# A change to a kernel

A Trainium2 kernel in Tile. Each change is traced through the code before it is run; then its result is given, and at the end why.

## The inputs

From the reference program:

~~~python
D_MODEL = 1024
BATCH = 1
SEQ = 1024
DEPTH = 2
N_MIXERS = 2
RMS_EPS = 1e-6
ROPE_THETA = 10000.0
Q_BLOCK = 128
MAX_POS_OFFSET = 4096
DA_HEADS = 8
DA_QK_DIM = 64
DA_V_DIM = 2 * DA_QK_DIM
DA_WIDTH = DA_HEADS * DA_V_DIM
MLA_HEADS = 8
MLA_Q_LORA = 384
MLA_KV_LORA = 256
MLA_NOPE = 128
MLA_ROPE = 64
MLA_V = 128
MLA_WIDTH = MLA_HEADS * MLA_V
MLA_IN = MLA_Q_LORA + MLA_KV_LORA + MLA_ROPE + MLA_WIDTH
DEPTH_2 = 1
HEAD_DIM = 64
A_GROUPS = 4
A_WIDTH = A_GROUPS * HEAD_DIM
CHUNK = 128
B_HEADS = 6
B_WIDTH = B_HEADS * HEAD_DIM
DIL_PAIRS = ((128, 1), (512, 4), (2048, 16))
C_HEADS_PER_GROUP = 2
C_GROUPS = len(DIL_PAIRS)
C_HEADS = C_GROUPS * C_HEADS_PER_GROUP
C_WIDTH = C_HEADS * HEAD_DIM
C_DILATIONS = tuple(d for (w, d) in DIL_PAIRS for _ in range(C_HEADS_PER_GROUP))
N_OFFSETS = DIL_PAIRS[0][0] // DIL_PAIRS[0][1] + 1
MIX_WIDTH = A_WIDTH + B_WIDTH + C_WIDTH
IN_WIDTH = 2 * A_WIDTH + 3 * B_WIDTH + 3 * C_WIDTH
D_FF = 2816
CONV_WIDTH = 3
EPS = 1e-6
def setup_inputs(seed=0):
    out = dict(first_inputs(seed))
    for name, value in second_inputs(seed + 1).items():
        if name != "x":
            out[name + "_2"] = value
    return out
def setup_inputs(seed=0):
    import zlib
    import numpy as np
    out = dict(_drawn_inputs(seed))
    spreads = {}
    factors = {'norm_g0': 5.215,
     'lam_q1': 125.824,
     'lam_k1': 64.0,
     'lam_q2': 8.0,
     'lam_k2': 8.0,
     'subln_g': 5.964,
     'ada_b1': 4.129,
     'norm_g1': 8.0,
     'q_a_norm_g': 8.0,
     'kv_a_norm_g': 8.0,
     'g_sgu_2': 5.542,
     'conv_b_2': 4.265,
     'b_sp_2': 2.851}
    for name, (base, spread) in spreads.items():
        noise = np.random.default_rng([zlib.crc32(name.encode()), seed]).standard_normal(out[name].shape)
        drawn = base * np.exp(spread * noise) if base else spread * noise
        out[name] = __import__('jax').numpy.asarray(drawn.astype(out[name].dtype))
    for name, factor in factors.items():
        out[name] = (out[name] * factor).astype(out[name].dtype)
    return out
~~~

## The kernel

This version passes the check below. Parts that the changes do not touch are left out, as marked.

~~~python
import math
from contextlib import ExitStack
from itertools import chain
import concourse.bass as bass
import concourse.tile as tile
from concourse import mybir
from concourse.masks import make_identity
F32 = mybir.dt.float32
F32R = mybir.dt.float32r
I32 = mybir.dt.int32
AF = mybir.ActivationFunctionType
ALU = mybir.AluOpType
AX = mybir.AxisListType.X
PSUM = bass.MemoryType.PSUM
DRAM = bass.MemoryType.DRAM
S = 1024
D = 1024
EPS = 1e-6
BIG = 1e30
ZMAX = 41.0
HP_A = 10
MSH = ()
LAG = 2
GATE = 4
EARLY = 3
EARLY_D = 3
LEAD_C = 4
HP_M = 40
HP_C = 40
HP_B = 20
ROPE_INV = [10000.0 ** (-i / 32.0) for i in range(32)]
CAPS = (
    dict(h4=20, kk=5, qq=5, ab=2, pt=12, e=6, v=3, z=3, wr=5, wh=3, wl=3, tb=3, t2=4, tf=3),
    dict(h4=18, kk=4, qq=6, ab=3, pt=12, e=6, v=3, z=3, wr=4, wh=3, wl=3, tb=3, t2=2, tf=4),
    dict(h4=18, kk=5, qq=4, ab=3, pt=8, e=5, v=4, z=3, wr=4, wh=3, wl=3, tb=2, t2=4, tf=4),
    dict(h4=28, kk=5, qq=4, ab=4, pt=24, e=4, v=4, z=4, wr=3, wh=8, wl=2, tb=3, t2=2, tf=4),
)
COLS = 488
def alternate(a, b):
    for _ in a:
        next(b, None)
        yield
    yield from b
def drain(g):
    for _ in g:
        pass
def ahead(tc, gen, offset):
    if not offset:
        yield from gen
        return
    while True:
        with tc.high_priority(offset):
            x = next(gen, drain)
        if x is drain:
            return
        yield x
def some(g, n):
    for _ in range(n):
        if next(g, drain) is drain:
            return
        yield
def merge(main, fill, lead=0):
    for _ in range(lead):
        next(fill, None)
    for _ in main:
        next(fill, None)
    drain(fill)
def pace(main, total, early, fill, n):
    w = done = 0
    for x in main:
        w += x or 1
        if next(early, 0) == 0:
            while done < n * w / total:
                next(fill, None)
                done += 1
    drain(early)
    drain(fill)
class Engine:
    def __init__(self, net, engine):
        self.net, self.engine = net, engine
    def __getattr__(self, name):
        f = getattr(self.engine, name)
        def call(*args, **kw):
            ins = f(*args, **kw)
            return self.net.tc.keep_in_program_order(ins) if self.net.pin else ins
        return call
class Engines:
    def __init__(self, net, nc):
        self.tensor, self.vector, self.scalar = Engine(net, nc.tensor), Engine(net, nc.vector), Engine(net, nc.scalar)
        self.gpsimd, self.sync = Engine(net, nc.gpsimd), Engine(net, nc.sync)
class Net:
    def __init__(self, ctx, tc, a):
        self.tc, self.a = tc, a
        self.pin = False
        self.nc = Engines(self, tc.nc)
        self.pools = [
            {t: ctx.enter_context(tc.tile_pool(name=f"p{i}_{t}", bufs=n)) for t, n in caps.items()}
            for i, caps in enumerate(CAPS)]
        self.phase = 0
        self.loads = {}
        cst = ctx.enter_context(tc.tile_pool(name="cst", bufs=1))
        self.cf = cst.tile([128, COLS], F32, tag="cf", name="cf")
        self.cr = cst.tile([128, 3, 128], F32R, tag="cr", name="cr")
        self.where, self.used, self.turn = {}, [0, 0], {}
        self.ps_s = ctx.enter_context(tc.tile_pool(name="ps_s", bufs=2, space=PSUM))
        self.ps_m = ctx.enter_context(tc.tile_pool(name="ps_m", bufs=4, space=PSUM))
        self.ps_t = ctx.enter_context(tc.tile_pool(name="ps_t", bufs=2, space=PSUM))
        self.ps_u = ctx.enter_context(tc.tile_pool(name="ps_u", bufs=2, space=PSUM))
        self.dr = ctx.enter_context(tc.tile_pool(name="dr", bufs=1, space=DRAM))
        self.n = 0
        self.mod = {}
    def load(self, tag, shape, dt=F32):
        n = self.loads.get((self.phase, tag), 0)
        self.loads[self.phase, tag] = n + 1
        t = self.t(tag, shape, dt)
        if self.phase and n < CAPS[self.phase][tag]:
            first = t[:, 0:1]
            while len(first.shape) > 2:
                first = first[:, :, 0]
            self.nc.gpsimd.tensor_copy(first, self.sign)
        return t
    def t(self, tag, shape, dt=F32):
        self.n += 1
        t = self.pools[self.phase][tag].tile([128, 1024], dt, tag=f"{tag}{self.phase}", name=f"{tag}_{self.n}")
        dims = "abcd"[:len(shape) - 1]
        t = t[:, 0:math.prod(shape[1:])]
        return t.rearrange(f"p ({' '.join(dims)}) -> p {' '.join(dims)}", **dict(zip(dims, shape[1:])))
    def pm(self, shape=(128, 512)):
        self.n += 1
        return self.ps_m.tile(list(shape), F32, tag="m", name=f"m_{self.n}")
    def pt(self, shape=(128, 512)):
        self.n += 1
        return self.ps_t.tile(list(shape), F32, tag="t", name=f"t_{self.n}")
    def pu(self, shape=(128, 512)):
        self.n += 1
        return self.ps_u.tile(list(shape), F32, tag="u", name=f"u_{self.n}")
    def pS(self, shape=(128, 1024)):
        self.n += 1
        return self.ps_s.tile(list(shape), F32, tag="s", name=f"s_{self.n}")
    def c(self, shape, name, dt=F32):
        r = dt == F32R
        n = 1 if r else shape[1]
        if name not in self.where:
            self.where[name] = self.used[r]
            self.used[r] += n
        o = self.where[name]
        return self.cr[:, o] if r else self.cf[:, o:o + n]
    def small(self, cols, tag):
        w, n = {"nm": (1, 3), "sum": (2, 4), "lse": (16, 2), "ld": (16, 1), "al": (16, 2), "ss": (8, 2)}[tag]
        self.turn[tag] = (self.turn.get(tag, -1) + 1) % n
        return self.c([128, w], f"{tag}{self.turn[tag]}")[:, 0:cols]
    def scratch(self, shape, name):
        return self.dr.tile(shape, F32, tag=name, name=name)
    def lo(self, lo, src, hi, eng=None):
        (eng or self.nc.vector).tensor_sub(lo, src, hi.bitcast(F32))
    def wblock(self, src, k, m, lo_eng=None):
        return self.wload([src], k, m, lo_eng)
    def wload(self, srcs, k, m, lo_eng=None):
        nc = self.nc
        hi, lo = self.t("wh", [128, k, m], F32R), self.t("wl", [128, k, m], F32R)
        mm = m // len(srcs)
        raw = self.load("wr", [128, k, m])
        for i, src in enumerate(srcs):
            nc.sync.dma_start(raw[:, :, i * mm:(i + 1) * mm], src.rearrange("(k p) m -> p k m", p=128))
        nc.scalar.copy(hi, raw)
        self.lo(lo, raw, hi, lo_eng or nc.gpsimd)
        return [(hi[:, i], lo[:, i]) for i in range(k)]
    def mm3(self, out, ws, rs, start=True, stop=True):
        n, last = 0, 3 * len(ws) - 1
        for (wh, wl), (rh, rl) in zip(ws, rs):
            for l, r in ((wh, rh), (wh, rl), (wl, rh)):
                self.nc.tensor.matmul(out, l, r, start=start and n == 0, stop=stop and n == last)
                n += 1
# ... lines 174 to 191 left out
    def columns(self, tile_name, width, names):
        self.turn_rows(tile_name, width, *self.load_rows(names), self.pm((128, 128)))
# ... lines 194 to 211 left out
    def turn_rows(self, tile_name, width, rows, off, where, ps):
        nc = self.nc
        nc.tensor.transpose(ps[:, 0:off], rows[0:off], self.ident[0:off, 0:off])
        cols = self.c([128, width], tile_name)
        nc.vector.tensor_copy(cols[:, 0:off], ps[:, 0:off])
        for nme, (o, j) in where.items():
            self.col[nme] = cols[:, o:o + j]
    def mask_tile(self, name, op, pattern, mult):
        nc = self.nc
        m = self.t("t2", [128, 128])
        nc.gpsimd.memset(m, 0.0)
        nc.gpsimd.affine_select(m, m, pattern, op, -BIG, base=0, channel_multiplier=mult)
        out = self.c([128, 128], name, F32R)
        nc.scalar.copy(out, m)
        return out
# ... lines 227 to 256 left out
    def scale_tables(self, f):
        for t in self.tabs:
            self.nc.gpsimd.tensor_scalar_mul(t[0:64], t[0:64], f)
    def sigmoid(self, sg, z, src):
        nc = self.nc
        nc.scalar.activation(sg, src, AF.Abs)
        nc.scalar.activation(sg, sg, AF.Exp, scale=-1.0)
        nc.scalar.activation(sg, sg, AF.Ln, bias=1.0)
        nc.vector.scalar_tensor_tensor(sg, z, 0.0, sg, ALU.min, ALU.subtract)
        nc.scalar.activation(sg, sg, AF.Exp)
    def silu_small(self, src, n, name):
        nc = self.nc
        out = self.c([128, n], name)
        t = self.small(n, "ss")
        self.sigmoid(t, src, src)
        nc.vector.tensor_mul(out, src, t)
        return out
# ... lines 274 to 300 left out
    def sum_cols(self, acc, out):
        nc = self.nc
        for c0 in range(0, 8, 4):
            ps = self.pm((128, 4, 128))
            for j in range(4):
                nc.tensor.transpose(ps[:, j], acc[:, (c0 + j) * 128:(c0 + j + 1) * 128], self.ident)
            nc.vector.reduce_sum(out[:, c0:c0 + 4], ps, axis=AX)
# ... lines 308 to 331 left out
    def scale_col(self, g, scale, name):
        out = self.c([128, g.shape[1]], name)
        self.nc.vector.scalar_tensor_tensor(out, scale, 1.0, g, ALU.add, ALU.mult)
        return out
    def stat_acc(self, acc, x, gcol=None, first=False, eng=None):
        nc = self.nc
        if first:
            nc.scalar.activation(acc, x, AF.Square, scale=1.0 if gcol is None else gcol)
            return
        sq = self.t("tf", [128, 512])
        nc.scalar.activation(sq, x, AF.Square, scale=1.0 if gcol is None else gcol)
        (eng or nc.gpsimd).tensor_add(acc, acc, sq)
    def stat_sum(self, acc):
        return self.stat_mm(self.stat_parts(acc), self.pm())
    def stat_parts(self, acc):
        hl = self.t("tf", [128, 2, 512], F32R)
        self.split(acc, hl)
        return hl
    def stat_mm(self, hl, ps):
        nc = self.nc
        nc.tensor.matmul(ps, self.ones_r, hl[:, 0], start=True, stop=False)
        nc.tensor.matmul(ps, self.ones_r, hl[:, 1], start=False, stop=True)
        return ps
    def split(self, src, t):
        self.nc.scalar.copy(t[:, 0], src)
        self.lo(t[:, 1], src, t[:, 0])
    def rsqrt_mean(self, out, sums, dim):
        nc = self.nc
        nc.scalar.activation(out, sums, AF.Ln, scale=1.0 / dim, bias=self.eps)
        nc.scalar.activation(out, out, AF.Exp, scale=-0.5)
        return out
    def stat_end(self, acc, dim):
        return self.rsqrt_mean(acc, self.stat_sum(acc), dim)
    def new_xt(self, tags):
        n = 8 // len(tags)
        tiles = [self.t(tag, [128, n, 512]) for tag in tags]
        return tiles, [t[:, i] for t in tiles for i in range(n)]
    def move_xt(self, xs, half, tiles, store):
        n = 8 // len(tiles)
        for g, t in enumerate(tiles):
            ap = xs[g * n * 128:(g + 1) * n * 128, half * 512:(half + 1) * 512].rearrange("(c p) t -> p c t", p=128)
            if store:
                self.nc.sync.dma_start(ap, t)
            else:
                self.nc.sync.dma_start(t, ap)
    def make_h(self, xt, rr, acol, bcol, scaled=None):
        nc = self.nc
        out = []
        for c in range(8):
            if scaled is None:
                if c % 2 == 0:
                    pair = self.t("tf", [128, 2, 512])
                t = pair[:, c % 2]
                nc.vector.scalar_tensor_tensor(t, xt[c], acol[:, c:c + 1], rr, ALU.mult, ALU.mult)
# ... lines 386 to 389 left out
    def h_chunk(self, c, t, bcol):
        nc = self.nc
        h = self.t("h4", [128, 2, 512], F32R)
        if c % 2:
            nc.scalar.activation(t, t, AF.Identity, bias=bcol[:, c:c + 1])
            nc.scalar.copy(h[:, 0], t)
            self.lo(h[:, 1], t, h[:, 0], nc.gpsimd)
        else:
            nc.scalar.activation(h[:, 0], t, AF.Identity, bias=bcol[:, c:c + 1])
            nc.vector.scalar_tensor_tensor(
                h[:, 1], t, bcol[:, c:c + 1], h[:, 0].bitcast(F32), ALU.add, ALU.subtract)
        return h[:, 0], h[:, 1]
    def operand(self, x, tag="h4", eng=None):
        t = self.t(tag, [128, 2, 512], F32R)
        self.nc.scalar.copy(t[:, 0], x)
        self.lo(t[:, 1], x, t[:, 0], eng)
        return t
    def rows(self, w, c0, m=128):
        def load():
            t = self.load("wr", [128, 2, 512])
            tv = t.rearrange("p i (k m) -> p (i k) m", k=4)
            for i in range(0, 128, m):
                self.nc.sync.dma_start(tv[:, :, i:i + m], w[:, c0:c0 + m].rearrange("(k p) m -> p k m", p=128))
            return t[:, 0], t[:, 1]
        return load
    def weights(self, load, early):
# ... lines 416 to 433 left out
        yield out
    def strassen(self, load, ops, box, tag, early=False):
        nc = self.nc
        wg = self.weights(load, early)
        ws = next(wg)
        def product(ps, i):
            wv = ws[i].rearrange("p l (k m) -> p l k m", k=4)
            self.mm3(ps, [(wv[:, 0, k], wv[:, 1, k]) for k in range(4)], [(t[:, 0], t[:, 1]) for t in ops[i]])
            return ps
# ... lines 443 to 463 left out
    def next_h(self, proj, xbox, acc, acol, shift):
        nc = self.nc
        hs, ops, phase = [], {}, self.phase
        for half in range(2):
            self.phase = phase
            drain(proj[half])
            self.phase = phase + 1
            xt, rr = xbox[half][1], self.stat_end(acc[:, half], D)
            for c in range(8):
# ... lines 473 to 479 left out
    def turn_ops(self, ops, b11, b12, b21, b22):
        nc = self.nc
        ops[3].append(self.operand(b22))
        nc.vector.tensor_sub(b11, b12, b11)
        ops[5].append(self.operand(b11))
        nc.gpsimd.tensor_sub(b12, b22, b12)
        ops[7].append(self.operand(b12))
        nc.gpsimd.tensor_sub(b11, b22, b11)
        ops[6].append(self.operand(b11))
        nc.gpsimd.tensor_sub(b21, b21, b11)
        ops[4].append(self.operand(b21))
    def start_pairs(self, pair, n, chunk, ops):
        nc = self.nc
        early = [pair(b, True) for b in range(n)]
        for _ in range(2):
            for g in early:
                next(g)
        for i in (3, 5, 7, 6, 4):
            ops[i] = []
        for c in range(4):
            self.turn_ops(ops, *chunk(c))
        for g in early:
            drain(g)
    def load_x(self):
        nc, a = self.nc, self.a
        toks = []
        for i in range(8):
            tk = self.t(("kk", "qq")[i // 4], [128, 1024])
            nc.sync.dma_start(tk, a["x"][0, i * 128:(i + 1) * 128, :])
            toks.append(tk)
        return toks
# ... lines 511 to 515 left out
        for half in range(2):
# ... lines 517 to 535 left out
    def proj(self, ws, hts, half, rows=128):
        ps = self.pm()
        self.mm3(ps[0:rows], ws, hts[half])
        return ps
    def rope_half(self, psa, psb, half, outs):
# ... lines 541 to 543 left out
        ah, al, bh, bl = outs
        t, u = self.t("tf", [128, 2, 512]), self.t("tf", [128, 2, 512])
        nc.vector.tensor_mul(t[:, 0], psa, cos)
        nc.vector.scalar_tensor_tensor(u[:, 0], psb, -1.0, sin, ALU.mult, ALU.mult)
# ... lines 548 to 573 left out
        for half in range(2):
# ... lines 575 to 603 left out
    def steps(self, g):
        while True:
            try:
                next(g)
            except StopIteration as e:
                return e.value
    def move(self, dst, src):
        self.nc.sync.dma_start(dst.bitcast(F32), src.bitcast(F32))
    def score(self, ps, q, j, kk, ks, stop=True):
        nc = self.nc
        nc.tensor.matmul(ps, q(0, j), kk[:, ks], start=True, stop=False)
        nc.tensor.matmul(ps, q(1, j), kk[:, ks], start=False, stop=stop)
    def v_tiles(self, w, cols, k, rs, perm=1, pair=False):
        nc = self.nc
        ws = self.wblock(w[:, cols:cols + 128], k, 128)
        v = [self.t("v", [128, 4, 2, 2, 64] if pair else [128, 8, 128], F32R) for _ in range(2)]
        vt = self.t("tf", [128, S])
        if perm > 1:
            n = 512 // perm
# ... lines 623 to 627 left out
        for half in range(2):
# ... lines 629 to 646 left out
    def silu_blocks(self, w, cols, hts, box, begun=None):
        nc = self.nc
        wss, zs = begun or ([self.wblock(w[:, c:c + 128], 8, 128) for c in cols], [self.t("z", [128, S]) for _ in cols])
        box += zs
        for half in range(1 if begun else 0, 2):
            for ws, z in zip(wss, zs):
                nc.scalar.copy(z[:, half * 512:half * 512 + 512], self.proj(ws, hts, half))
                if half:
                    sg = self.t("tf", [128, S])
                    self.sigmoid(sg, z, z)
                    nc.gpsimd.tensor_mul(z, z, sg)
                yield
    def exp_row(self, ps, scale, sm):
        nc = self.nc
        nm = self.small(1, "nm")
        nc.vector.reduce_max(nm, ps, axis=AX, negate=True)
        if scale != 1.0:
            nc.vector.tensor_scalar_mul(nm, nm, scale)
        e = self.t("e", [128, S])
        nc.scalar.activation(e, ps, AF.Exp, bias=nm, scale=scale, accum_out=sm)
        return e
    def pt_new(self, n=8):
        return [self.t("pt", [128, 2, 512], F32R) for _ in range(n)]
# ... lines 670 to 683 left out
    def pv(self, v, pts):
        ps = self.pm()
        self.mm3(ps, [(v[0][:, k], v[1][:, k]) for k in range(8)],
                 [(pts[2 * (k // 2)][:, k % 2], pts[2 * (k // 2) + 1][:, k % 2]) for k in range(8)])
        return ps
    def out_proj(self, w, ots, gcol, xs_in, xs_out, half, tags, stats, accs, box):
        nc = self.nc
        tiles, xt = self.new_xt(tags)
        box += [tiles, xt]
        self.move_xt(xs_in, half, tiles, False)
        for n in range(8):
            ws = self.wblock(w[:, n * 128:(n + 1) * 128], 8, 128)
# ... lines 696 to 698 left out
            for acc, gc in zip(accs, stats):
                self.stat_acc(acc, xt[n], None if gc is None else gc[:, n:n + 1], first=n == 0, eng=nc.vector)
            w_ = 8 // len(tiles)
            if xs_out is not None and n % w_ == w_ - 1:
# ... lines 703 to 706 left out
    def keep_o(self, o):
        t = self.t("h4", [128, 2, 512], F32R)
        self.nc.scalar.copy(t[:, 0], o)
        self.lo(t[:, 1], o, t[:, 0])
        return t[:, 0], t[:, 1]
    def put_o(self, o, od, c, half, ots):
        if ots is None:
            self.nc.sync.dma_start(od[c, :, half * 512:half * 512 + 512], o)
        else:
            ots[half][c] = self.keep_o(o)
    def load_o(self, od, half, cs, ots, fac=None):
        nc = self.nc
        sl = slice(half * 512, half * 512 + 512)
        for cc in cs:
            c0, n = cc[0], len(cc)
            raw = self.t("tf", [128, n, 512])
            nc.sync.dma_start(raw, od[c0:c0 + n, :, sl].rearrange("c p t -> p c t"))
            if fac is not None and c0 >= 5:
# ... lines 725 to 731 left out
                ots[c] = self.keep_o(raw[:, i])
            yield
    def last_head(self, att, w0, w1, early, loads, proj, hold=0):
        w = done = 0
        for x in att:
            w += x or 1
            if w <= w0:
                if next(early, drain) is drain:
                    next(loads[0], None)
                    next(loads[0], None)
            else:
                drain(early)
                drain(loads[0])
                while done * w1 < (8 - hold) * (w - w0):
                    next(proj, None)
                    if not hold:
                        next(loads[1], None)
                    done += 1
        for _ in proj:
            next(loads[1], None)
        drain(loads[1])
    def at(self, g, place, fn, *args, phase=0):
        self.table.setdefault(g, []).append((place, len(self.table.get(g, ())), fn, args, phase))
    def run_table(self):
        self.pin = True
        for g in range(min(self.table), max(self.table) + 1):
            for _, _, fn, args, self.phase in sorted(self.table.get(g, ()), key=lambda e: e[:2]):
                fn(*args)
        self.pin = False
        self.phase = 0
    def weight_block(self, g, srcs, view, phase=0):
        nc = self.nc
        ws, box = [], []
        def load():
            raw = self.load("wr", [128, 1024])
            for dst, src in srcs(raw):
                nc.sync.dma_start(dst, src)
            box.append(raw)
        def first():
            hi, lo = self.t("wh", [128, 1024], F32R), self.t("wl", [128, 1024], F32R)
            h, l, src, _ = view(hi, lo, box[0])
            nc.scalar.copy(h, src)
            box.append((hi, lo))
        def rest():
            hi, lo = box[1]
            h, l, src, parts = view(hi, lo, box[0])
            self.lo(l, src, h, nc.gpsimd)
            ws.extend(parts)
        self.at(g - 3, 95, load, phase=phase)
        self.at(g - 2, 92, first, phase=phase)
        self.at(g - 1, 35, rest, phase=phase)
        return ws
    def plain_block(self, g, w, phase=0):
        def view(hi, lo, raw):
            parts = [tuple(x[:, k * 128:k * 128 + 128] for x in (hi, lo)) for k in range(8)]
            return hi, lo, raw, parts
        srcs = lambda raw: [(raw.rearrange("p (k m) -> p k m", k=8), w.rearrange("(k p) m -> p k m", p=128))]
        return self.weight_block(g, srcs, view, phase)
    def rope_block(self, g, w, half, qcol, kcol):
        def view(hi, lo, raw):
            hi, lo = (x.rearrange("p (i k m) -> p i k m", i=2, k=4) for x in (hi, lo))
            src = raw.rearrange("p (k q s i f) -> p i (k q s) f", k=4, q=2, s=2, i=2)
            h, l = (x.rearrange("p i k (s f) -> p i (k s) f", f=32) for x in (hi, lo))
            return h, l, src, [(hi[:, :, k], lo[:, :, k]) for k in range(4)]
        def srcs(raw):
            raw = raw.rearrange("p (k i m) -> p k i m", k=4, i=2)
            return [(raw[:, :, i], w[half * 512:half * 512 + 512, c0:c0 + 128].rearrange("(k p) m -> p k m", p=128))
                    for i, c0 in enumerate((qcol, kcol))]
        return self.weight_block(g, srcs, view)
    def unit(self, g, ws, rs, read, phase=0, place=10):
        box = []
        def part(i):
            if i == 0:
                box.append(self.pu())
            sl = slice(4 * i, 4 * i + 4)
            self.mm3(box[0], ws()[sl], rs()[sl], start=i == 0, stop=i == 1)
        self.at(g, 60, part, 0, phase=phase)
        self.at(g, 80, part, 1, phase=phase)
        self.at(g + 1, place, lambda: read(box[0]), phase=phase)
    def da_v(self, g, w, hts, v):
        nc = self.nc
        ws = self.plain_block(g, w)
        def read(half, ps):
            if half == 0:
                v.append(self.t("tf", [128, S]))
            nc.scalar.copy(v[-1][:, half * 512:half * 512 + 512], ps)
        def turns(half):
            if half == 0:
                v[:0] = [self.t("v", [128, 8, 128], F32R) for _ in range(2)]
            ps = self.pt((128, 4, 128))
            for i in range(4):
                nc.tensor.transpose(ps[:, i], v[-1][:, half * 512 + i * 128:half * 512 + i * 128 + 128], self.ident)
            ks = slice(4 * half, 4 * half + 4)
            nc.scalar.copy(v[0][:, ks], ps)
            self.lo(v[1][:, ks], ps, v[0][:, ks])
        for half in range(2):
            self.unit(g + half, lambda: ws, lambda half=half: hts[half], lambda ps, half=half: read(half, ps))
            self.at(g + half + 1, 90, turns, half)
    def da_z(self, g, w, hts, z):
        nc = self.nc
        ws = self.plain_block(g, w)
        def read(half, ps):
            if half == 0:
                z.append(self.t("z", [128, S]))
            nc.scalar.copy(z[0][:, half * 512:half * 512 + 512], ps)
        def abs_exp():
            sg = self.t("tf", [128, S])
            z.append(sg)
            nc.scalar.activation(sg, z[0], AF.Abs)
            nc.scalar.activation(sg, sg, AF.Exp, scale=-1.0)
        def ln():
            nc.scalar.activation(z[1], z[1], AF.Ln, bias=1.0)
        def both():
            nc.vector.scalar_tensor_tensor(z[1], z[0], 0.0, z[1], ALU.min, ALU.subtract)
        def exp():
            nc.scalar.activation(z[1], z[1], AF.Exp)
        def mul():
            nc.gpsimd.tensor_mul(z[0], z[0], z[1])
        for half in range(2):
            self.unit(g + half, lambda: ws, lambda half=half: hts[half], lambda ps, half=half: read(half, ps))
        self.at(g + 2, 90, abs_exp)
        self.at(g + 3, 11, ln)
        self.at(g + 3, 91, both)
        self.at(g + 4, 11, exp)
        self.at(g + 4, 66, mul)
    def da_qk(self, g, w, qcol, kcol, hts, kk, qt):
        nc = self.nc
        ws = [self.rope_block(g, w, i, qcol, kcol) for i in range(2)]
        held = {}
        def read(half, i, ps):
            sl = slice(half * 512, half * 512 + 512)
            cos, sin = self.tabs[0][:, sl], self.tabs[1][:, sl]
            if i == 0:
                held["t"], held["u"] = self.t("tf", [128, 2, 512]), self.t("tf", [128, 2, 512])
            t, u = held["t"], held["u"]
            nc.vector.tensor_mul(t[:, i], ps, cos)
            if i == 0:
                nc.vector.tensor_mul(u[:, 1], ps, sin)
            else:
                nc.vector.scalar_tensor_tensor(u[:, 0], ps, -1.0, sin, ALU.mult, ALU.mult)
                nc.gpsimd.tensor_add(t, t, u)
        def parts():
            held["ab"] = [self.t("ab", [128, 2, 512], F32R) for _ in range(2)]
            for i, x in enumerate(held["ab"]):
                self.split(held["t"][:, i], x)
        def moves(half):
            if half == 0:
                kk.extend(self.t("kk", [128, S], F32R) for _ in range(2))
            q = [self.t("qq", [128, 2, 512], F32R) for _ in range(2)]
            qt.append(q)
            ab = held["ab"]
            for qk in (1, 0):
                for s in range(2):
                    for d in range(2):
                        for i in range(2):
                            r = slice(64 * d + 32 * i, 64 * d + 32 * i + 32)
                            x = slice(64 * qk + 32 * s, 64 * qk + 32 * s + 32)
                            if qk:
                                self.move(kk[s][r, half * 512:half * 512 + 512], ab[i][x, d])
                            else:
                                self.move(q[s][r], ab[i][x])
        for half in range(2):
            for i in range(2):
                self.unit(g + 2 * half + i, lambda i=i: [(h[:, i], l[:, i]) for y in ws for h, l in y],
                          lambda half=half: hts[half], lambda ps, half=half, i=i: read(half, i, ps), place=34)
            self.at(g + 2 * half + 2, 90, parts)
            self.at(g + 2 * half + 3, 12, moves, half)
    def da_tile(self, n, kk, q, pts):
        nc = self.nc
        box = []
        def scores():
            sm = self.small(2, "sum")
            box.append(sm)
            for s in range(2):
                ps = self.pS()
                for kh in range(2):
                    ks = slice(kh * 512, kh * 512 + 512)
                    for hl in range(2):
                        x = q()[s][:, hl, n % 4 * 128:n % 4 * 128 + 128]
                        nc.tensor.matmul(ps[:, ks], x, kk[s][:, ks], start=hl == 0, stop=hl == 1)
                nm = self.small(1, "nm")
                nc.vector.reduce_max(nm, ps, axis=AX, negate=True)
                box.append((ps, nm))
        def exp(s):
            e = self.t("e", [128, S])
            nc.scalar.activation(e, box[1 + s][0], AF.Exp, bias=box[1 + s][1], accum_out=box[0][:, s:s + 1])
            box[1 + s] = e
        def sums():
            sm, _, e1 = box
            nc.vector.reciprocal(sm, sm)
            nc.gpsimd.tensor_scalar(e1, e1, sm[:, 1:2], self.neglam, ALU.mult, ALU.mult)
        def combine():
            sm, e0, e1 = box
            nc.vector.scalar_tensor_tensor(e0, e0, sm[:, 0:1], e1, ALU.mult, ALU.add)
        def turns(g):
            if n % 4 == 0:
                pts.extend([None] * 8)
            qs = slice(n % 4 * 128, n % 4 * 128 + 128)
            ps = self.pt((128, 4, 128))
            for i in range(4):
                kt = 4 * g + i
                nc.tensor.transpose(ps[:, i], box[1][:, kt * 128:kt * 128 + 128], self.ident)
            if n % 4 == 0:
                pts[4 * g:4 * g + 4] = [self.t("pt", [128, 2, 512], F32R) for _ in range(4)]
            for i in range(0, 4, 2):
                nc.scalar.copy(pts[4 * g + i][:, :, qs], ps[:, i:i + 2])
            for i in range(0, 4, 2):
                self.lo(pts[4 * g + i + 1][:, :, qs], ps[:, i:i + 2], pts[4 * g + i][:, :, qs])
        self.at(n, 30, scores)
        self.at(n, 32, exp, 0)
        self.at(n, 52, exp, 1)
        self.at(n, 65, sums)
        self.at(n + 1, 33, combine)
        self.at(n + LAG, 50, turns, 0)
        self.at(n + LAG, 70, turns, 1)
    def da_output(self, h, half, v, pts, z, od, ots):
# ... lines 948 to 951 left out
        def product():
            ps = self.pu()
            self.mm3(ps, [(v[0][:, k], v[1][:, k]) for k in range(8)],
                     [(pts[2 * (k // 2)][:, k % 2], pts[2 * (k // 2) + 1][:, k % 2]) for k in range(8)])
            box.append(ps)
        def read():
            t2 = self.t("t2", [128, 2, 512])
            acc, o = t2[:, 0], t2[:, 1]
            self.stat_acc(acc, box[0], first=True)
            nc.scalar.activation(o, box[0], AF.Copy, scale=self.subg)
            box.extend([acc, o, self.stat_parts(acc)])
        def sums():
            box.append(self.stat_mm(box[3], self.pt()))
        def norm():
            self.rsqrt_mean(box[1], box[4], 128)
        def scale():
            nc.vector.tensor_mul(box[2], box[2], box[1])
        def gated():
            nc.vector.tensor_mul(box[2], box[2], z[0][:, sl])
            if h == 7:
                ots[half][h] = self.keep_o(box[2])
        def put():
            nc.sync.dma_start(od[h, :, sl], box[2])
        self.at(g, 55, product)
        self.at(g + 1, 10, read)
        if h == 7:
            self.at(g + 1, 85, sums)
            self.at(g + 2, 11, norm)
            self.at(g + 2, 34, scale)
            self.at(g + 2, 36, gated)
        else:
            self.at(g + 2, 45, sums)
            self.at(g + 2, 53, norm)
            self.at(g + 2 + half, 92, scale)
            self.at(g + 3, 93, gated)
            self.at(g + 4, 12, put)
    def da_chunks(self, g, od, half, cs, ots):
        nc = self.nc
        box = []
        def load():
            raw = self.t("tf", [128, len(cs), 512])
            box.append(raw)
            nc.sync.dma_start(raw, od[cs[0]:cs[0] + len(cs), :, half * 512:half * 512 + 512].rearrange("c p t -> p c t"))
        def keep():
            for i, c in enumerate(cs):
                ots[half][c] = self.keep_o(box[0][:, i])
        self.at(g, 12, load)
        self.at(g + 1, 90, keep)
    def da_mods(self, steps, cs, jobs):
        nc = self.nc
        steps = iter(steps)
        held = {}
        def load(w, grp, k, n):
            held[n] = self.load("wr", [128, 1024])
            nc.sync.dma_start(held[n], w[k * 128:(k + 1) * 128, grp * 1024:(grp + 1) * 1024])
        def chunk(k, n, out):
            wt = held.pop(n)
            if k == 0:
                held[out] = self.t("t2", [128, 1024])
                nc.vector.tensor_scalar_mul(held[out], wt, cs[:, 0:1])
            else:
                acc = held[out]
                nc.vector.scalar_tensor_tensor(acc, wt, cs[:, k:k + 1], acc, ALU.mult, ALU.add)
        def end(out, b, grp):
            acc, col = held.pop(out), self.mod[out]
            for c0 in range(0, 8, 4):
                ps = self.pt((128, 4, 128))
                for j in range(4):
                    nc.tensor.transpose(ps[:, j], acc[:, (c0 + j) * 128:(c0 + j + 1) * 128], self.ident)
                nc.vector.reduce_sum(col[:, c0:c0 + 4], ps, axis=AX)
            nc.vector.tensor_add(col, col, b[:, grp * 8:(grp + 1) * 8])
# ... lines 1023 to 1031 left out
    def da_project(self, g, w, ots, gate, xs_in, xs_out, half, tags, acc, box):
        nc = self.nc
        def load():
            tiles, xt = self.new_xt(tags)
            box.extend([tiles, xt])
            self.move_xt(xs_in, half, tiles, False)
        def read(n, ps):
            xt = box[1]
            nc.vector.scalar_tensor_tensor(xt[n], ps, gate()[:, n:n + 1], xt[n], ALU.mult, ALU.add)
            self.stat_acc(acc()[:, half], xt[n], None, first=n == 0, eng=nc.vector)
        def store(n):
            ap = xs_out[(n - 1) * 128:(n + 1) * 128, half * 512:(half + 1) * 512]
            nc.sync.dma_start(ap.rearrange("(c p) t -> p c t", p=128), box[0][n // 2])
# ... lines 1045 to 1050 left out
    def da_next(self, g, per, half, acc, xbox, cols, out):
        nc = self.nc
        box = []
        def parts():
            box.append(self.stat_parts(acc()[:, half]))
        def sums():
            rr = acc()[:, half]
            self.rsqrt_mean(rr, self.stat_mm(box[0], self.pt()), D)
        def chunk(c):
            if c % 2 == 0:
                box.append(self.t("tf", [128, 2, 512]))
            t = box[-1][:, c % 2]
            acol, bcol = cols()
            nc.vector.scalar_tensor_tensor(t, xbox[1][c], acol[:, c:c + 1], acc()[:, half], ALU.mult, ALU.mult)
            out.append(self.h_chunk(c, t, bcol))
        self.at(g, 20, parts)
        self.at(g, 72, sums)
        for c in range(8):
# ... lines 1069 to 1087 left out
    def layer0(self):
# ... lines 1089 to 1094 left out
        toks = self.load_x()
        first = lambda g, nme: self.modulation_first(cs, a["ada_w0"], self.col["ada_b0"], g, nme, "ab", "h4")
        (tiles0, xt0, rr0), (tiles1, xt1, rr1) = self.turn_x(toks)
        first(1, "scale0")
        acol = self.scale_col(self.col["norm_g0"], self.mod["scale0"], "acol0")
        space = [self.t("z", [128, 2, 512]), self.t("z", [128, 2, 512]), self.t("v", [128, 2, 512]), self.t("v", [128, 2, 512])]
        scaled = [t[:, i] for t in space for i in range(t.shape[1])]
        for c in range(8):
            nc.vector.scalar_tensor_tensor(scaled[c], xt0[c], acol[:, c:c + 1], rr0, ALU.mult, ALU.mult)
        first(0, "shift0")
        self.rope_tables("positions")
        self.scale_tables(0.125)
# ... lines 1107 to 1109 left out
        for half, tiles in enumerate((tiles0, tiles1)):
# ... lines 1111 to 1146 left out
        def begin():
            cols["acc"] = self.t("z", [128, 2, 512])
            self.sign = cols["acc"][:, 0, 0:1]
        acc = lambda: cols["acc"]
        def scale():
            cols["a"] = self.scale_col(self.col["norm_g1"], self.mod["scale1"], "acol1")
        self.at(63, 12, begin)
        self.at(70, 12, scale)
        for half, tags in enumerate((("kk", "kk", "ab", "ab"), ("pt",) * 4)):
# ... lines 1156 to 1164 left out
            def read(ps):
                z1.append(self.t("z", [128, S]))
                nc.scalar.copy(z1[-1][:, 0:512], ps)
# ... lines 1168 to 1170 left out
    def lora_norm(self, w, c0, n, dim, gcol, hts, tags, box):
# ... lines 1172 to 1175 left out
        for b in range(n):
            ws = self.wblock(w[:, c0 + b * 128:c0 + (b + 1) * 128], 8, 128)
            raw = self.t("e", [128, S])
            for half in range(2):
                ps = self.proj(ws, hts, half)
                r = raw[:, half * 512:half * 512 + 512]
                nc.vector.tensor_copy(r, ps)
                self.stat_acc(accs[half], r, first=b == 0)
            raws.append(raw)
        yield
# ... lines 1186 to 1198 left out
    def mla_kpe(self, w, c0, hts, kd):
        nc = self.nc
        ws = self.wload([w[:, c0:c0 + 64]] * 2, 8, 128)
        kpe = self.t("e", [128, S], F32R)
        t, sw, hi = self.t("tf", [128, S]), self.t("tf", [128, S]), self.t("tf", [128, S], F32R)
        for half in range(2):
            nc.scalar.copy(t[:, half * 512:half * 512 + 512], self.proj(ws, hts, half))
# ... lines 1206 to 1244 left out
    def split_psum(self, ps, dst):
        self.nc.scalar.copy(dst[:, 0], ps)
        self.lo(dst[:, 1], ps, dst[:, 0])
# ... lines 1248 to 1251 left out
        for half in range(2):
# ... lines 1253 to 1265 left out
        for half in range(2):
# ... lines 1267 to 1271 left out
    def mla_v(self, h, wkv, ckv, box):
        box.append((yield from self.v_tiles(wkv, h * 256 + 128, 2, ckv)))
    def mla_attention(self, h, qn, qp, kn, vbox, kpe, zd, od, ots=None):
        nc = self.nc
        scale = 192.0 ** -0.5
        for half in range(2):
# ... lines 1278 to 1281 left out
            for slot in range(4):
# ... lines 1283 to 1286 left out
                for kh in range(2):
                    ks = slice(kh * 512, kh * 512 + 512)
                    o = ps[:, ks]
                    q, k = qn[half], kn[kh]
                    nc.tensor.matmul(o, q[:, 0, ql], k[:, 0], start=True, stop=False)
                    nc.tensor.matmul(o, q[:, 0, ql], k[:, 1], start=False, stop=False)
                    nc.tensor.matmul(o, q[:, 1, ql], k[:, 0], start=False, stop=False)
                    nc.tensor.matmul(o, qp[0][:, qs], kpe[:, ks], start=False, stop=False)
                    nc.tensor.matmul(o, qp[1][:, qs], kpe[:, ks], start=False, stop=True)
                r = self.small(1, "sum")
                e = self.exp_row(ps, scale, r)
# ... lines 1298 to 1305 left out
    def layer1(self, hts, begun):
# ... lines 1307 to 1313 left out
        def zp():
            for hs in ((0, 1, 2), (3,), (4,), (5,), (6,), (7,)):
                box = []
                yield from self.silu_blocks(w, [704 + h * 128 for h in hs], hts, box, begun if hs[0] == 0 else None)
                for h, z in zip(hs, box):
                    nc.sync.dma_start(zd[h], z)
# ... lines 1320 to 1346 left out
        def head(h, box):
            return self.mla_head(h, a["w_q_b"], a["w_kv_b"], qa, ckv, qpe, box)
# ... lines 1349 to 1376 left out
        for half in range(2):
# ... lines 1378 to 1381 left out
            rr = self.rsqrt_mean(acc, sums, D)
            rr2 = self.t("tf", [128, 512])
            nc.vector.tensor_mul(rr2, rr, rr)
            nc.vector.tensor_mul(accg, sums_g, rr2)
# ... lines 1386 to 1394 left out
    def gelu(self, ps, dst):
        nc = self.nc
        c1 = 2.0 * math.sqrt(2.0 / math.pi)
        nc.scalar.copy(dst, ps)
        pair = self.t("tf", [128, 2, 512])
        t, sg = pair[:, 0], pair[:, 1]
        nc.scalar.activation(t, ps, AF.Square)
        nc.vector.tensor_scalar(t, t, 0.044715 * c1, c1, ALU.mult, ALU.add)
        nc.vector.tensor_mul(t, t, dst)
        self.sigmoid(sg, t, t)
        nc.gpsimd.tensor_mul(dst, dst, sg)
    def mixer_a(self, w, hts, od):
# ... lines 1407 to 1419 left out
        for b in range(2):
# ... lines 1421 to 1454 left out
            for half in range(2):
                ps = self.pm((128, 4, 128))
                for i in range(4):
                    nc.tensor.transpose(ps[:, i], m[:, 4 * half + i].rearrange("p g c -> p (g c)"), self.ident)
                y = self.t("tf", [128, 4, 128])
                nc.vector.scalar_tensor_tensor(
                    y, ps, self.col["g_sgu_2"][:, b:b + 1], bsp[:, b:b + 1].to_broadcast([128, 4, 128]),
# ... lines 1462 to 1471 left out
        for half in range(2):
# ... lines 1473 to 1489 left out
    def mixer_v(self, w, cols, hts, perm, box):
        box.append((yield from self.v_tiles(w, cols, 8, hts, perm=perm, pair=True)))
    def fold(self, ps, y, e):
        nc = self.nc
        a0, b0 = 64 * e, 64 * (1 - e)
        t = self.t("t2", [128, 512])
        nc.scalar.copy(t[a0:a0 + 64], ps[b0:b0 + 64])
        yv = y[a0:a0 + 64]
        tv, pv = t[a0:a0 + 64], ps[a0:a0 + 64]
        if len(yv.shape) == 3:
            tv, pv = (x.rearrange("p (r i) -> p r i", r=yv.shape[1]) for x in (tv, pv))
        nc.vector.tensor_add(yv, pv, tv)
    def mixer_b_attention(self, p, kk, q, vbox, od, ots=None):
        nc = self.nc
        for half in range(2):
            y = self.t("t2", [128, 512])
            for e in range(2):
                pts = self.pt_new(4 + 4 * half)
                for slot in range(4):
# ... lines 1509 to 1512 left out
                    for k0 in range(0, wd, 512):
# ... lines 1514 to 1516 left out
                        if last:
                            nc.tensor.matmul(ps[:, qs], self.ident_r, self.off_b, start=False, stop=True)
                    zs = ps[:, 0:wd]
                    u = self.t("e", [128, S])[:, 0:wd]
# ... lines 1521 to 1542 left out
    def mixer_c_qk(self, w, g, d, hts, box):
        kk, qt = yield from self.qk_rope(w, 1664 + g * 128, 2048 + g * 128, hts, perm=d)
        if d == 1:
            qf = [lambda hl, j, s=s: qt[s][j // 4][:, hl, (j % 4) * 128:(j % 4) * 128 + 128] for s in range(2)]
        else:
            qf = [lambda hl, j, s=s: qt[s][hl][:, j * 128:j * 128 + 128] for s in range(2)]
        box += [kk, qf]
    def mixer_c_attention(self, g, d, kk, q, vbox, lse, od):
# ... lines 1551 to 1554 left out
        for e in range(2):
            stat = self.small(16, "lse")
            for half in range(2):
# ... lines 1558 to 1587 left out
                nc.vector.reduce_sum(den, z3, axis=AX)
                parts = [[i for i, j in enumerate(js) if prev(j)] if a_ == 0 and wide else list(range(4))
                         for a_ in range(np_)]
                o = self.pm()
                pts = []
                for a_ in range(np_):
                    tp = self.pm((128, 4, 128))
                    for i in parts[a_]:
                        nc.tensor.transpose(tp[:, i], z[:, i, a_], self.ident)
                    pt = self.t("pt", [128, 2, 4, 128], F32R)
                    st = parts[a_][1] - parts[a_][0] if len(parts[a_]) > 1 else 1
                    sl = slice(parts[a_][0], parts[a_][-1] + 1, st)
                    nc.scalar.copy(pt[:, 0, sl], tp[:, sl])
                    self.lo(pt[:, 1, sl], tp[:, sl], pt[:, 0, sl])
                    pts.append(pt)
                v = vbox[0]
                for i, j in enumerate(js):
                    todo = [(a_, hl) for a_ in range(np_) if i in parts[a_] for hl in range(2)]
                    for n, (a_, hl) in enumerate(todo):
                        kt = j - (np_ - 1 - a_)
# ... lines 1608 to 1657 left out
        def qk(i, box):
            return self.mixer_c_qk(w, i, dil[i], hts, box) if i < 3 else self.mixer_b_qk(w, i - 3, hts, box)
# ... lines 1660 to 1662 left out
        def qkv(i, box, vbox):
            yield from qk(i, box)
            yield from self.mixer_v(w, vcol(i), hts, dil[i] if i < 3 else 1, vbox)
# ... lines 1666 to 1698 left out
    def conv(self, u, j):
        nc = self.nc
        col = lambda i: self.col[f"conv_w{i}"][:, j:j + 1]
        t = self.t("e", [128, S])
        nc.scalar.activation(t, u, AF.Identity, scale=col(2), bias=self.col["conv_b_2"][:, j:j + 1])
        for i, sh in ((1, 1), (0, 2)):
            nc.vector.scalar_tensor_tensor(t[:, sh:], u[:, 0:S - sh], col(i), t[:, sh:], ALU.mult, ALU.add)
        return t
    def ffn(self, hs, ops):
# ... lines 1708 to 1711 left out
        def up(b, early):
            box = []
            yield from self.strassen([self.rows(w, b * 128), self.rows(w, (nb + b) * 128)], ops, box, "z", early)
            gc, vc = self.conv(box[0], b), self.conv(box[1], nb + b)
            nc.scalar.activation(gc, gc, AF.Silu)
            nc.gpsimd.tensor_mul(gc, gc, vc)
            nc.sync.dma_start(act[b], gc)
            if b == nb - GATE:
                self.sign = gc[:, 0:1]
        self.start_pairs(up, EARLY, lambda c: (hs[0][c], hs[1][c], hs[0][c + 4], hs[1][c + 4]), ops)
        for b in range(EARLY, nb):
            drain(up(b, False))
        wd = a["w_down_2"][0]
        ys = [self.scratch([8, 128, S], f"y{i}") for i in range(2)]
        for y, k0 in zip(ys, (0, 8)):
            ops = {}
            for i, k in ((1, k0), (2, k0 + 4)):
                ops[i] = []
                for c in (0, 2):
                    raw = self.load("tf", [128, 2, 512])
                    nc.sync.dma_start(raw, act[k + c:k + c + 2, :, 0:512].rearrange("c p t -> p c t"))
                    ops[i] += [self.operand(raw[:, x]) for x in range(2)]
            def chunk(k):
                raw = self.load("tf", [128, 2, 512])
                nc.sync.dma_start(raw, act[k].rearrange("p (a t) -> p a t", a=2))
                return raw[:, 0], raw[:, 1]
            def pair(n, early):
                box = []
                w = wd[k0 * 128:k0 * 128 + 1024]
                yield from self.strassen([self.rows(w, (2 * n + i) * 128) for i in range(2)], ops, box, "z", early)
                for i, x in enumerate(box):
                    nc.sync.dma_start(y[2 * n + i], x)
# ... lines 1744 to 1746 left out
        for half in range(2):
# ... lines 1748 to 1814 left out
    def run(self):
        self.setup()
        begun = self.layer0()
        self.phase = 1
        hts = self.layer1(*begun)
        self.phase = 2
        hs = self.mixers(hts)
        self.phase = 3
        self.ffn(*hs)
def body(tc, a):
    with ExitStack() as ctx:
        Net(ctx, tc, a).run()
_INS = [
# ... lines 1828 to 1832 left out
def kernel(**inputs):
# ... lines 1834 to 1839 left out
    given["inv4"] = np.tile(np.array(ROPE_INV, np.float32), 4).reshape(128, 1)
    for n, v in given.items():
        arrays[f"in_{n}_dram"] = v
        aps[n] = nc.dram_tensor(f"in_{n}_dram", v.shape, mybir.dt.from_np(v.dtype), kind="ExternalInput").ap()
    aps["out"] = nc.dram_tensor("out_0_dram", (1, S, D), F32, kind="ExternalOutput").ap()
# ... lines 1845 to 1849 left out
~~~

## The check

Each version is built for the chip and then run in the instruction-level simulator with its race detector on. The run must end, and the outputs must be finite and agree with the reference within bounds. A version can fail by a data race, a semaphore race, a deadlock, NaN or inf, wrong values, a read of memory that it has not written, or a refusal by the build. The simulator fills memory that was never written with NaN and refuses most reads of bytes that still belong to an earlier tile. Tile gives a tile its slot at its first write; tiles of one tag take their slots in the order in which the code first writes them, while other ready work may be reordered; a deadlock over slots is found when the kernel is built.

## Change 1, to the kernel above

~~~diff
--- before.py
+++ after.py
@@ -894,8 +894,8 @@
             for i in range(2):
                 self.unit(g + 2 * half + i, lambda i=i: [(h[:, i], l[:, i]) for y in ws for h, l in y],
                           lambda half=half: hts[half], lambda ps, half=half, i=i: read(half, i, ps), place=34)
-            self.at(g + 2 * half + 2, 90, parts)
-            self.at(g + 2 * half + 3, 12, moves, half)
+            self.at(*((g + 4, 90) if half else (g + 3, 56)), parts)
+            self.at(g + 4 + half, 12, moves, half)
     def da_tile(self, n, kk, q, pts):
         nc = self.nc
         box = []
@@ -982,9 +982,9 @@
         else:
             self.at(g + 2, 45, sums)
             self.at(g + 2, 53, norm)
-            self.at(g + 2 + half, 92, scale)
-            self.at(g + 3, 93, gated)
-            self.at(g + 4, 12, put)
+            self.at(g + 2 + 2 * half, 92, scale)
+            self.at(g + 3 + half, 93, gated)
+            self.at(g + 4 + half, 12, put)
     def da_chunks(self, g, od, half, cs, ots):
         nc = self.nc
         box = []
~~~

### Trace

1. Hunks.
- Hunk 1 (`da_qk`): half 0 `parts` moves from (g+2, 90) to (g+3, 56); half 0 `moves` from (g+3, 12) to (g+4, 12). Half 1 stays at (g+4, 90) and (g+5, 12). Touches `held["t"]`, `held["ab"]`, tags tf, ab (2 slots in phase 0), kk, qq.
- Hunk 2 (`da_output`, h<7): half 0 is unchanged at (g+2, 92), (g+3, 93), (g+4, 12). Half 1 `scale` moves from g+3 to g+4, `gated` from g+3 to g+4, `put` from g+4 to g+5. Touches t2 (4 slots), z (3 slots), `od`.

2. Table order. `run_table` walks g upward and sorts by `(place, index)`. The functions run in that order at trace time, so `held` holds whatever the last earlier call stored. `unit(G, ..., place=34)` puts `read` at (G+1, 34), with G = g + 2·half + i:
- read(0,0) at (g+1, 34)
- read(0,1) at (g+2, 34)
- read(1,0) at (g+3, 34)
- read(1,1) at (g+4, 34)

3. Which tile does half 0 `parts` now see? `read` has `if i == 0: held["t"], held["u"] = self.t("tf", ...), self.t("tf", ...)`. Before the change, `parts` at (g+2, 90) came after read(0,1) and before read(1,0), so `held["t"]` was half 0's finished tile. Now it sits at (g+3, 56), and 56 > 34, so read(1,0) runs first. `held` is one dict for both halves, and `parts` takes no half argument. It therefore picks up half 1's new tile.

4. What has been written in that tile by (g+3, 56)? read(1,0) with i=0 does `tensor_mul(t[:, 0], ps, cos)` and `tensor_mul(u[:, 1], ps, sin)`. Only columns 0:512 of `t` are written. `t[:, 1]` (columns 512:1024) is first written by `tensor_mul(t[:, i], ps, cos)` in read(1,1), at (g+4, 34). The `tensor_add(t, t, u)` also comes only then.

5. `parts` by hand, `self.split(held["t"][:, i], x)`:
- i=0: `scalar.copy(x[:, 0], t[:, 0])` reads written data, but from the wrong half and without the sine term.
- i=1: `scalar.copy(x[:, 0], t[:, 1])` reads columns 512:1024 that no instruction has written under this tile. The slot has been assigned by the i=0 write in step 4, so these bytes are either unwritten or left from an earlier tf tile. The later write in read(1,1) is traced after this read and is ordered behind it. This happens on the first head, on every schedule.

6. Does a slot deadlock stop the build first?
- tf, 3 slots: half 0 takes t0 and u0 at g+1. Nothing now reads t0 after `tensor_add(t, t, u)`, so both free at g+2, earlier than before. t1 and u1 are taken at g+3 and free at (g+4, 90) and (g+4, 34), as before. Pressure on tf drops.
- ab, 2 slots: the first pair is written at (g+3, 56) and read by `moves(0)` at (g+4, 12). The second pair is written at (g+4, 90), after those reads are issued, and read at (g+5, 12). `held["ab"]` is the pair intended for each `moves`, so this rotation closes.
- kk and qq: first writes for half 0 come one step later, which lengthens no lifetime. The consumers in `da_tile` index `kk[s]` and `q()` at trace time. The step g for each head is set in `layer0`, which is left out, so the distance to those consumers cannot be read.

7. Hunk 2 order for half 1: `norm` (g+2, 53), `scale` (g+4, 92), `gated` (g+4, 93), `put` (g+5, 12). The chain on `box[2]` stays in order. The PSUM tile `box[4]` is read by `norm` and is not held longer. The t2 tile lives one step longer, from g+1 to g+5. With 4 slots, the two halves and one `da_mods` accumulator make three at a time unless heads overlap closely; the step list for `da_mods` is left out. `z[0]` is read one step later, with 3 slots in the pool. The `da_chunks` load of `od` must follow `put`, and its step is in lines left out. No fault follows from the printed lines here.

8. Weighing. The read of `t[:, 1]` in step 5 is certain and is met in the first `da_qk`. Wrong values or NaN from the misplaced half would come only afterwards. A slot deadlock from the longer t2 or z lifetimes is possible but is not shown by the printed code. The forecast is that the build goes through and the simulator stops at the `scalar.copy` in `split`, on bytes this tile has not written.

Verdict before the run: it reads memory that it has not written, or goes out of bounds (chance of passing: 2 in 100).

### Result

The version read memory that it had not written, or went out of bounds.

~~~text
RuntimeError: Attempt to read data for sbuf tensor tf_196_1261 (id: 145) accessed memory that's potentially conflicting with
  - tf_177_1125 (line 124, 
~~~

## Trying a fix

Steps 3 to 5 found it: `tf_196_1261` is likely half 1's tile, read where `tf_177_1125` (line 124) used the slot; the message is cut there. Half 0's `parts` must precede place 34 of g+3. Separate `held` entries would overlap three `tf` tiles in three slots.

~~~diff
--- before.py
+++ after.py
@@ -895,5 +895,5 @@
                 self.unit(g + 2 * half + i, lambda i=i: [(h[:, i], l[:, i]) for y in ws for h, l in y],
                           lambda half=half: hts[half], lambda ps, half=half, i=i: read(half, i, ps), place=34)
-            self.at(*((g + 4, 90) if half else (g + 3, 56)), parts)
+            self.at(*((g + 4, 90) if half else (g + 3, 33)), parts)
             self.at(g + 4 + half, 12, moves, half)
     def da_tile(self, n, kk, q, pts):
~~~

At (g+3, 33) `held["t"]` is still half 0's finished tile, and its last reads precede the first writes of half 1's pair at 34. The later `moves` and the output delays stay. `ab` still rotates in two slots. Its `tf` tile lives slightly longer, but is gone before the next pair. The main remaining risks are the longer `t2` lifetime and a `da_chunks` load before a delayed `put`, both resting on left-out steps; a pass is more likely. Chance of passing: 79 in 100.

The patched version passed the check.

The run confirms the cause and the build found no slot deadlock; the patched version was not run on a chip. It cures the fault but gives up the delay from place 33 to 56. "must precede place 34" is too strong: a name per half would also keep the right tile, and three `tf` tiles fit three slots if no other is live. `held["t"]` and `held["ab"]` stay shared, protected by places alone. The output delays passed with it, untested alone.

## Why change 1 failed

The rule comes from the code: `run_table` calls the entries in `(g, place)` order, and a Python name gives whatever tile was stored in it last. In the passing kernel, place (g+2, 90) protected half 0's `parts`: it ran after `read` had finished the tile and before the next `read` with i=0 replaced it.

A chip would be harmed too (not run): half 0's q and k would come from half 1's cosine term and stale bytes.

The trace in hindsight. Steps 3 to 5 decided it. One clause of step 6 is false: only t0 frees earlier than before, while u0 is last read by `tensor_add(t, t, u)` at (g+2, 34) in both versions. Step 6 counted only `da_qk`'s tf tiles, leaving out those of `da_v`, `da_z`, `stat_parts` and `da_chunks`, and its kk and qq check rested on `layer0`, left out. Step 7 rested on left-out lines of `da_mods`, `da_output` and `layer0`. The patched version keeps the later `moves`, `scale`, `gated` and `put` and passed, so none of these delays brought a slot deadlock or a wrong order of `put` and the `da_chunks` load. Step 5's "unwritten or left from an earlier tf tile" resolves to the earlier tile.

To carry over. When a table entry is moved later, list what runs between its old and new place and check whether any of it reassigns the Python name through which the entry finds its tile. A name shared by both halves, like `held["t"]`, then points at the next half's partly written tile.
